# A change to a kernel

A Trainium2 kernel in raw Bass. Each change is traced through the code before it is run; then its result is given, and at the end why.

## The inputs

From the reference program:

~~~python
D_MODEL = 1024
BATCH = 1
SEQ = 512
DEPTH = 1
HEAD_DIM = 64
MIX_WIDTH = D_MODEL
NSA_WIDTH = MIX_WIDTH // 2
DSA_WIDTH = MIX_WIDTH - NSA_WIDTH
NSA_HEADS = NSA_WIDTH // HEAD_DIM
NSA_KV_HEADS = 2
NSA_KV_W = NSA_KV_HEADS * HEAD_DIM
DSA_HEADS = DSA_WIDTH // HEAD_DIM
DSA_KV_HEADS = 2
DSA_KV_W = DSA_KV_HEADS * HEAD_DIM
IDX_HEADS = 4
IDX_DIM = 64
CMP_BLOCK = 32
CMP_STRIDE = 16
CMP_HIDDEN = 256
SEL_BLOCK = 64
SEL_TOPN = 16
WINDOW = 512
DSA_TOPK_MAX = 256
ROPE_THETA = 10000.0
EPS = 1e-6
Q_BLOCK = 128
SEL_Q_BLOCK = 64
NEG = -1e30
FORCE = 1e6
ATTN_SCALE = HEAD_DIM ** -0.5
IN_WIDTHS = (NSA_WIDTH, NSA_KV_W, NSA_KV_W, NSA_KV_W, NSA_KV_W, NSA_KV_W, NSA_KV_W,
             3 * NSA_HEADS, NSA_WIDTH,
             DSA_WIDTH, DSA_KV_W, DSA_KV_W, IDX_HEADS * IDX_DIM, IDX_DIM, IDX_HEADS, DSA_WIDTH)
IN_COLS = sum(IN_WIDTHS)
DEPTH_2 = 2
CTX_LEN = 256
GRID_W = 64
N_MOD = 9
GROUP_W = 256
MIX_W = 4 * GROUP_W
FNET_HEADS = 4
FNET_HD = GROUP_W // FNET_HEADS
def setup_inputs(seed=0):
    out = dict(first_inputs(seed))
    for name, value in second_inputs(seed + 1).items():
        if name != "x":
            out[name + "_2"] = value
    return out
def setup_inputs(seed=0):
    import zlib
    import numpy as np
    out = dict(_drawn_inputs(seed))
    spreads = {}
    factors = {'norm_gain': 8.0,
     'nsa_q_gain': 8.0,
     'nsa_kc_gain': 30.849,
     'nsa_ks_gain': 8.0,
     'nsa_kw_gain': 8.0,
     'cmp_pe_k': 8.0,
     'cmp_k_b1': 29.246,
     'cmp_pe_v': 11.666,
     'cmp_v_b1': 64.0,
     'dsa_q_gain': 8.0,
     'dsa_k_gain': 8.0,
     'ctx_2': 200.0,
     'c_ctx_2': 66.968,
     'g_q_2': 200.0,
     'w_uq_2': 23.048,
     'g_kv_2': 200.0,
     'g_sgu_2': 200.0,
     'b_sgu_2': 200.0,
     's_pool_2': 175.488,
     'g_ffn2_2': 115.296,
     'b_ada_2': 5.333,
     'g_ffn1_2': 8.0,
     'w13_ffn1_2': 5.049,
     'w2_ffn1_2': 5.227,
     'g_mix_2': 19.602,
     'w_fnet_2': 64.0,
     'w_sgu_2': 3.789,
     'w_pool_2': 3.756,
     'w_ukv_2': 8.0}
    for name, (base, spread) in spreads.items():
        noise = np.random.default_rng([zlib.crc32(name.encode()), seed]).standard_normal(out[name].shape)
        drawn = base * np.exp(spread * noise) if base else spread * noise
        out[name] = jnp.asarray(drawn.astype(out[name].dtype))
    for name, factor in factors.items():
        out[name] = (out[name] * factor).astype(out[name].dtype)
    return out
~~~

## The kernel

This version passes the check below. Parts that the changes do not touch are left out, as marked.

~~~python
from contextlib import ExitStack, contextmanager
from itertools import count
import concourse.bass as bass
from concourse import mybir
P = 128
SERIAL = count()
F32 = mybir.dt.float32
F32R = mybir.dt.float32r
ALU = mybir.AluOpType
ACT = mybir.ActivationFunctionType
AX_X = mybir.AxisListType.X
D = 1024
KT = D // P
SEQ = 512
QT = SEQ // P
HD = 64
HEADS = 8
GROUPS = 2
PER_GROUP = HEADS // GROUPS
# ... lines 20 to 22 left out
CMP_PAD = 32
# ... lines 24 to 36 left out
ROW_COLS = _at - 3 * P
ROFF = {n: a - 3 * P for n, a in ROFF.items()}
COL_TILES = [("kc", 0), ("vc", 0), ("qi", 0), ("qi", 2), ("ki", 0), ("ks", 0), ("kw", 0), ("k_d", 0)]
# ... lines 40 to 45 left out
KEY_AT = dict(ks=0, kw=2, k_d=4)
KI_AT, N_KEYS = 6, 7
# ... lines 48 to 51 left out
N_ROT = _at
SCALE = HD ** -0.5
EPS = 1e-6
NEG = -2.0 ** 100
# ... lines 56 to 58 left out
TOK = SEQ + CTX
TT = TOK // P
N_MOD = 9
LAYERS = 2
FF = 2816
FT = FF // P
GW = 256
MH = 4
# ... lines 67 to 79 left out
    def __init__(self, sem, n=0):
        self.sem, self.n = sem, n
# ... lines 82 to 94 left out
    def link(self, ins):
        self.wait(self.mark(ins))
# ... lines 97 to 100 left out
    def sb(self, name, shape, dt=F32):
        return self.ctx.enter_context(self.nc.sbuf_tensor(name, shape, dt))
# ... lines 103 to 114 left out
    def __init__(self, c, sb=None):
# ... lines 116 to 121 left out
        self.rounded = c.tally("w_rounded").sem
# ... lines 123 to 132 left out
        for dst, src in parts:
# ... lines 134 to 151 left out
    c.ident = c.sb("ident", [P, P])
# ... lines 153 to 157 left out
    c.PS = c.ctx.enter_context(nc.psum_tensor("PS", [P, 8, 512], F32))
# ... lines 159 to 173 left out
    def __init__(self, c, sb, n, tag, made=False):
# ... lines 175 to 182 left out
        first, self.made = not self.made, True
# ... lines 184 to 189 left out
    def __init__(self, c, sb, spans, gains, shifts, tag, sq=None):
# ... lines 191 to 263 left out
        self.rounded = c.tally("x_rounded")
# ... lines 265 to 309 left out
def project_rows(c, ring, x, w, col0, n_cols, tiles, out, after=None, beside=None, share=None):
# ... lines 311 to 314 left out
    done = 2 if ring.ahead else 0
# ... lines 316 to 321 left out
    def bank(s, j):
        if first_use:
            return c.PS[:, 4 * (s % 2) + j, 0:256]
        return c.PS[:, 4 * (s % 2) + j // 2, (j % 2) * 256:(j % 2) * 256 + 256]
    with nc.Block() as block:
# ... lines 327 to 390 left out
        def _(pe):
            def products_of(i, k, js):
# ... lines 393 to 395 left out
                for j in js:
                    tok = slice(ts[j] * P, (ts[j] + 1) * P)
# ... lines 398 to 430 left out
def load_first(c, ring, x, dram, after):
    nc = c.nc
    loaded = [c.tally(f"lf_loaded{t}").sem for t in range(QT)]
    gain_in, squared, rooted, scaled, turned, rounded, split = (
        c.tally("lf_" + n).sem for n in ("gain_in", "squared", "rooted", "scaled", "turned", "rounded", "split"))
    with scope(nc) as sb:
        room = c.hT.rearrange("p k n -> p (k n)")
        rows, gain, sq = room[:, 0:QT * D].rearrange("p (t n) -> p t n", t=QT), room[:, QT * D:QT * D + D], room[:, QT * D + D:QT * D + 2 * D]
# ... lines 439 to 497 left out
def project_first(c, sb, ring, x, T, Q, KK, KL, Vx, rows, dram):
# ... lines 499 to 510 left out
    turned, stacked, split_done, key_ones = (c.tally("fp_" + n).sem for n in ("turned", "stacked", "split_done", "key_ones"))
    room = c.hT.rearrange("p k n -> p (k n)")
    X, XS = (room[:, i * 4 * SEQ:(i + 1) * 4 * SEQ].rearrange("p (q n) -> p q n", q=4) for i in range(2))
# ... lines 514 to 530 left out
    with nc.Block() as block:
# ... lines 532 to 547 left out
        def _(act):
            def stack(i):
                for n in tiles(i, rotated):
# ... lines 551 to 553 left out
                    if name in HEAD_AT:
                        at = HEAD_AT[name] + h
# ... lines 556 to 599 left out
        def _(dve):
# ... lines 601 to 627 left out
            def split(i):
                for n in tiles(i, rotated):
# ... lines 630 to 632 left out
                    if name in HEAD_AT:
                        at = HEAD_AT[name] + h
# ... lines 635 to 638 left out
                    else:
                        for g in range(GROUPS):
                            half, at = slice(g * HD, (g + 1) * HD), KEY_AT[name] + g
# ... lines 642 to 657 left out
        def _(pe):
# ... lines 659 to 665 left out
            def rows_of(i, t):
# ... lines 667 to 669 left out
                tok = slice(t * P, (t + 1) * P)
# ... lines 671 to 696 left out
def compress(c, T, KKc, KLc, Vc, dram, share):
    nc = c.nc
    w_in, small_in = c.tally("cmp_w_in"), c.tally("cmp_small_in")
    shifted, added = c.tally("cmp_shifted"), c.tally("cmp_added")
# ... lines 701 to 704 left out
    with scope(nc) as sb:
# ... lines 706 to 712 left out
        S = room[:, 0:4 * SEQ].rearrange("p (i g n) -> p i g n", i=2, g=GROUPS)
# ... lines 714 to 719 left out
        with nc.Block() as block:
# ... lines 721 to 741 left out
            def _(pe):
                pe.wait_ge(added.sem, 5)
# ... lines 744 to 765 left out
            def _(act):
# ... lines 767 to 776 left out
                nc.scalar.activation(kraw[:].rearrange("p g d -> p (g d)"), c.PS[0:CMP_PAD, 4, 0:GROUPS * HD],
                                     ACT.Copy).then_inc(silu_done.sem, 1)
                act.wait_ge(summed.sem, 1)
                nc.scalar.activation(rt[:], ss[:], ACT.Sqrt, bias=c.eps[0:CMP_PAD], scale=1.0 / HD).then_inc(rooted.sem, 1)
                act.wait_ge(kturned.sem, 1)
                nc.scalar.activation(KKc[:].rearrange("p g c -> p (g c)"), c.PS[:, 6, 0:GROUPS * CMP_PAD], ACT.Copy).then_inc(kmoved.sem, 1)
            @block.vector
            def _(dve):
                ch = c.dve.on(dve)
                nc.vector.memset(G, 0.0).then_inc(added.sem, 1)
# ... lines 787 to 789 left out
                dve.wait_ge(added.sem, 1)
                dve.wait_ge(small_in.sem, 16 * 8)
                dve.wait_ge(shifted.sem, 16 * 8)
                for i in range(2):
                    for g in range(GROUPS):
# ... lines 795 to 800 left out
                        last.then_inc(added.sem, 1)
# ... lines 802 to 804 left out
                nc.vector.reduce_sum(ss[:], sq[:], AX_X).then_inc(summed.sem, 1)
# ... lines 806 to 810 left out
                for a in range(2):
                    lo, hi = a * 32, a * 32 + 32
                    last = nc.vector.tensor_tensor(B[:, :, lo:hi], kraw[:, :, 32 - lo:64 - lo],
                                                   sin[:, None, lo:hi].to_broadcast([CMP_PAD, GROUPS, 32]), ALU.mult)
                ch.link(last)
                for a in range(2):
                    last = nc.vector.tensor_tensor(R2[:, :, a, :], A[:], B[:], ALU.add)
                last.then_inc(normed.sem, 1)
                dve.wait_ge(out_done.sem, 2)
                nc.vector.tensor_scalar(Vc[0:CMP_PAD, :, 0:HD], c.PS[0:CMP_PAD, 5, 0:GROUPS * HD].rearrange("p (g d) -> p g d", g=GROUPS),
                                        valid[:], None, ALU.mult)
# ... lines 822 to 828 stand in the diff
    with scope(nc) as sb:
        R = sb("ix_r", [P, 2, SEQ])
        wi = sb("ix_w", [P, QT, IDX_HEADS])
# ... lines 832 to 838 stand in the diff
                    if n >= 4:
                        pe.wait_ge(relu.sem, n - 3)
                    keys = (t + 1) * P
                    tok = slice(t * P, (t + 1) * P)
                    half = slice(HD * (h % 2), HD * (h % 2) + HD)
                    q = HEAD_AT["qi"] + h
                    nc.tensor.matmul(c.PS[:, n % 4, 0:keys], Q[:, q, tok], KK[:, KI_AT, 0:keys], start=True, stop=False)
                    nc.tensor.matmul(c.PS[:, n % 4, 0:keys], Q[half, q, tok], KL[half, KI_AT, 0:keys], start=False, stop=True
                                     ).then_inc(scored.sem, 1)
            @block.scalar
            def _(act):
                for n, (t, h) in enumerate(items):
                    act.wait_ge(scored.sem, n + 1)
                    if n >= 2:
                        act.wait_ge(added.sem, n - 1)
                    keys = (t + 1) * P
                    nc.scalar.activation(R[:, n % 2, 0:keys], c.PS[:, n % 4, 0:keys], ACT.Relu, scale=HD ** -0.5).then_inc(relu.sem, 1)
            @block.vector
# ... lines 857 to 863 stand in the diff
                    prev = tri[:, SEQ - keys:SEQ] if h == 0 else dst
                    dve.wait_ge(relu.sem, n + 1)
                    if h > 0:
                        dve.wait_ge(added.sem, n)
                    nc.vector.scalar_tensor_tensor(dst, R[:, n % 2, 0:keys], wi[:, t, h:h + 1], prev, ALU.mult,
                                                   ALU.add).then_inc(added.sem, 1)
class FirstUnit:
    def __init__(self, t, branch):
        self.t, self.branch = t, branch
        self.tiles = 1 if branch == "cmp" else t + 1
        self.keys = CMP_PAD if branch == "cmp" else (t + 1) * P
# ... lines 875 to 899 stand in the diff
    top = sb("top", [P, 8])
    first, row_first = [0], [0]
    for u in units:
# ... lines 903 to 931 stand in the diff
        def _(pe):
# ... lines 933 to 953 stand in the diff
                u = units[i]
                tok = slice(u.t * P, (u.t + 1) * P)
                heads = slice(u.head0 + PER_GROUP * g, u.head0 + PER_GROUP * (g + 1))
                keys = slice(0, CMP_PAD) if u.branch == "cmp" else slice(kt * P, (kt + 1) * P)
                k_hi, k_lo = (KKc[:, g, keys], KLc[0:68, g, keys]) if u.branch == "cmp" else (KK[:, u.kv + g, keys], KL[0:68, u.kv + g, keys])
                out = c.PS[0:CMP_PAD if u.branch == "cmp" else P, 2 + n % 2, :]
                if n >= 2:
                    pe.wait_ge(expd, n - 1)
# ... lines 962 to 968 stand in the diff
                elif u.branch == "dsa" and u.t > 0:
                    if g == 0 and kt == 0:
                        pe.wait_ge(picked, u.t)
                    mask = chosen_mask[:, sc_at[u.t] + kt * P:sc_at[u.t] + (kt + 1) * P]
                elif kt == u.t:
                    mask = trir[:]
                nc.tensor.matmul(out, k_hi, Q[:, heads, tok], start=True, stop=False)
                if mask is not None:
                    nc.tensor.matmul(out, mask, identr[:, None, :].to_broadcast([P, PER_GROUP, P]), start=False, stop=False)
                nc.tensor.matmul(out, k_lo, QR[0:68, i % 3, PER_GROUP * g:PER_GROUP * (g + 1), :], start=False, stop=True).then_inc(scored, 1)
            def weigh(n):
                i, g, kt = items[n]
                u = units[i]
                pe.wait_ge(expd, n + 1)
                if kt == 0 and i >= 1:
                    pe.wait_ge(kept, GROUPS * (i - 1) + g + 1)
                if u.branch == "cmp":
                    e, v = E[0:CMP_PAD, n % 3, :], Vc[0:CMP_PAD, g, :]
                else:
                    e, v = E[:, n % 3, :], Vx[:, kt, u.kv + g, :]
                nc.tensor.matmul(c.PS[0:66, 4 + g, :], v, e, start=(kt == 0), stop=(kt == u.tiles - 1)).then_inc(weighed, 1)
            def back(i):
# ... lines 991 to 1000 stand in the diff
                    nc.tensor.matmul(c.PS[:, 4 + j % 4, 0:P], c.ident[:], c.ident[:], start=True, stop=True)
                if i >= 1:
                    turn(i - 1)
            for n, (i, g, kt) in enumerate(items):
                score(n)
                if n >= 1:
                    weigh(n - 1)
                m, last = n - first[i], first[i + 1] - first[i]
                if m == 1 and i >= 1:
                    back(i - 1)
                if m == 0 and i + 2 < n_units:
                    turn(i + 2)
                if i + 3 < n_units:
                    k = units[i + 3].row_items
                    for j in range(m * k // last, (m + 1) * k // last):
                        row(i + 3, j)
            weigh(len(items) - 1)
            back(n_units - 1)
        @block.scalar
        def _(act):
            def copy_q(i):
                u = units[i]
                tok = slice(u.t * P, (u.t + 1) * P)
                if i >= 3:
                    act.wait_ge(scored, first[i - 2])
                for half in range(2):
                    last = nc.scalar.activation(QR[0:HD, i % 3, half:HEADS:2, :], Q[half * HD:(half + 1) * HD, u.head0 + half:u.head0 + HEADS:2, tok].bitcast(F32),
                                                ACT.Copy)
                last.then_inc(copied, 1)
            def move(i):
# ... lines 1031 to 1038 stand in the diff
                k = CMP_PAD if u.branch == "cmp" else P
                act.wait_ge(scored, n + 1)
                if n >= 3:
                    act.wait_ge(weighed, n - 2)
                nc.scalar.activation(E[0:k, n % 3, :], c.PS[0:k, 2 + n % 2, :], ACT.Exp, scale=SCALE).then_inc(expd, 1)
            def keep(i, g):
                act.wait_ge(weighed, last_item(i, g) + 1)
# ... lines 1046 to 1052 stand in the diff
            nc.scalar.activation(gates[:], rows[:, :, ROFF["gate"]:ROFF["gate"] + 3 * HEADS], ACT.Sigmoid).then_inc(gated, 1)
            for t in range(QT):
                z = rows[:, t, ROFF["z_n"]:ROFF["z_n"] + D]
                nc.scalar.activation(z, z, ACT.Silu).then_inc(z_ready, 1)
            for i in range(2):
                copy_q(i)
                move(i)
            for n, (i, g, kt) in enumerate(items):
                exp(n)
                if n == first[i] and i >= 1:
                    keep(i - 1, 1)
                if n == last_item(i, 0) + 1:
                    keep(i, 0)
                if n == first[i] and i + 2 < n_units:
                    copy_q(i + 2)
                    move(i + 2)
            keep(n_units - 1, 1)
        @block.gpsimd
        def _(pool):
            steps = [0]
            def done(ins):
                ins.then_inc(added, 1)
# ... lines 1075 to 1081 stand in the diff
                    pool.wait_ge(added, steps[0])
                for g in range(GROUPS):
                    last = nc.gpsimd.tensor_tensor(QR[64:68, i % 3, PER_GROUP * g:PER_GROUP * (g + 1), :],
                                                   Rv[64:68, i % 2, g, None, :].to_broadcast([4, PER_GROUP, P]),
                                                   negeye[64:68, :, None].to_broadcast([4, PER_GROUP, P]), ALU.mult)
                last.then_inc(spread, 1)
                pool.wait_ge(spread, i + 1)
            def add(i):
                u = units[i]
                if u.branch == "cmp":
                    return
                pool.wait_ge(finished, i + 1)
                pool.wait_ge(z_ready, QT)
                at, z_at = (512, ROFF["z_d"]) if u.branch == "dsa" else (0, ROFF["z_n"])
                dst, z = O[:, u.t, at:at + 512], rows[:, u.t, z_at:z_at + 512]
# ... lines 1097 to 1099 left out
                else:
                    done(nc.gpsimd.tensor_tensor(dst, dst, new, ALU.add))
                    pool.wait_ge(added, steps[0])
                if u.branch == "win":
                    done(nc.gpsimd.tensor_tensor(dst, dst, z, ALU.mult))
            for i in range(2):
                spread_max(i)
            for i in range(n_units):
                if i + 2 < n_units:
                    spread_max(i + 2)
                if i >= 1:
                    add(i - 1)
            add(n_units - 1)
# ... lines 1113 to 1138 stand in the diff
                ch.link(nc.vector.max(top[:], s))
                ch.link(nc.vector.match_replace(s, top[:], s, TAKEN))
                if r == TOPK // 8 - 1:
                    nc.vector.tensor_scalar(chosen_mask[:, sc_at[t]:sc_at[t] + (t + 1) * P], s, TAKEN_LIMIT, NEG,
                                            ALU.is_ge, ALU.mult).then_inc(picked, 1)
            def finish(i):
                u = units[i]
                dve.wait_ge(backed, i + 1)
                ps = c.PS[:, 6:8, 0:4 * 66].rearrange("p g (h d) -> p g h d", h=PER_GROUP)
                f = co[:, i % 2, :].rearrange("p (g h) -> p g h", g=GROUPS)
                ch.link(nc.vector.reciprocal(f, ps[:, :, :, HD]))
                if u.gate is not None:
                    if i == 0:
                        dve.wait_ge(gated, 1)
                    gate = gates[:, u.t].rearrange("p (g h b) -> p g h b", g=GROUPS, b=3)[:, :, :, u.gate]
                    ch.link(nc.vector.tensor_tensor(f, f, gate, ALU.mult))
                if u.branch == "cmp":
                    dst = O[:, u.t, 0:512].rearrange("p (g h d) -> p g h d", g=GROUPS, h=PER_GROUP)
                else:
                    if i >= 2:
                        dve.wait_ge(added, adds[i - 2])
                    dst = tmp[:, i % 2].rearrange("p (g h) d -> p g h d", g=GROUPS)
                for g in range(GROUPS):
                    last = nc.vector.tensor_tensor(dst[:, g], ps[:, g, :, 0:HD], f[:, g, :, None].to_broadcast([P, PER_GROUP, HD]), ALU.mult)
                last.then_inc(finished, 1)
            adds = []
# ... lines 1165 to 1187 stand in the diff
    def __init__(self, q, k, v, mask, group, at, scale, needs=0):
        self.q, self.k, self.v, self.mask, self.group, self.at, self.scale = q, k, v, mask, group, at, scale
        self.needs = needs
        self.keys = P * len(v)
        self.pieces = [(a, min(4, len(v) - a)) for a in range(0, len(v), 4)]
def attend(c, sb, tag, units, s_banks, pt_banks, out_banks, finish, between=None, chosen=None, share=None):
    nc = c.nc
    names = ["scored", "masked", "expd", "turned", "weighed", "drained"]
    scored, masked, expd, turned, weighed, drained = (c.tally("at_" + x) for x in names)
    b = {t: t.n for t in (scored, masked, expd, turned, weighed, drained)}
    moved = [c.tally("at_moved_even"), c.tally("at_moved_odd")]
    bm = [t.n for t in moved]
    most = max(u.keys for u in units)
    S = sb("at_s_" + tag, [P, 2, most])
# ... lines 1202 to 1205 left out
    first = [0]
# ... lines 1207 to 1212 left out
    with nc.Block() as block:
# ... lines 1214 to 1219 left out
        def _(pe):
            def score(i):
# ... lines 1222 to 1227 left out
                last.then_inc(scored.sem, 1)
            def turn(p):
                i, a, n = pieces[p]
                pe.wait_ge(expd.sem, b[expd] + i + 1)
                if p >= NPT:
                    pe.wait_ge(moved[(p - NPT) % 2].sem, bm[(p - NPT) % 2] + (p - NPT) // 2 + 1)
# ... lines 1234 to 1236 left out
                last.then_inc(turned.sem, 1)
            def weigh(p):
                i, a, n = pieces[p]
                u = units[i]
                pe.wait_ge(moved[p % 2].sem, bm[p % 2] + p // 2 + 1)
# ... lines 1242 to 1244 left out
                bank = out_banks[u.group % n_out]
# ... lines 1246 to 1249 left out
                last.then_inc(weighed.sem, 1)
# ... lines 1251 to 1286 left out
        def _(dve):
            ch = c.dve.on(dve)
            def mask(i):
# ... lines 1290 to 1335 left out
def project_cols(c, ring, x, w, tiles, spans, drain, after=None, wide=None, refill=None):
# ... lines 1337 to 1340 left out
    done = 2 if ring.ahead else 0
# ... lines 1342 to 1346 left out
    def ps(s, j, n, width):
# ... lines 1348 to 1430 left out
def turn_rows(c, tiles, n_tok_tiles, out, ring=None, refill=None):
    nc = c.nc
    turned, rounded, split = c.tally("tr_turned"), c.tally("tr_rounded"), c.tally("tr_split")
    b = {t: t.n for t in (turned, rounded, split)}
    items = [(j, a, min(a + 4, n_tok_tiles)) for j in range(len(tiles)) for a in range(0, n_tok_tiles, 4)]
    with nc.Block() as block:
# ... lines 1437 to 1450 left out
        def _(act):
            for n, (j, a, e) in enumerate(items):
                dst = out(j, a * P, e * P)
# ... lines 1454 to 1459 left out
        def _(dve):
            for n, (j, a, e) in enumerate(items):
                dst = out(j, a * P, e * P)
# ... lines 1463 to 1476 left out
class Ada:
# ... lines 1478 to 1486 left out
        self.silu_done, self.done = c.tally("cond_silu").sem, c.tally("ada_done").sem
        self.loaded = [c.tally(f"ada_loaded{i}").sem for i in range(self.SLOTS)]
        self.at = 0
        self.stages = 0
    def load_small(self, sp):
        for dst, src in self.small:
            sp.dma_start(dst, src).then_inc(self.small_in, 16)
class AdaShare:
    def __init__(self, ada, s, bufs, product, shares, finish, earlier=None):
# ... lines 1496 to 1499 left out
        self.first = ada.at
# ... lines 1501 to 1511 left out
    def load(self, sp, i):
        ada = self.ada
        for n in self.of(i):
            if n >= ada.SLOTS:
                sp.wait_ge(ada.done, n - ada.SLOTS + 1)
            sp.dma_start(self.bufs[n % ada.SLOTS], ada.w[n]).then_inc(ada.loaded[n % ada.SLOTS], 16)
    def vector(self, dve, ch, i):
        ada, nc = self.ada, self.ada.nc
        for n in self.of(i):
# ... lines 1521 to 1524 left out
            if n > self.first:
                dve.wait_ge(ada.done, n)
# ... lines 1527 to 1531 left out
            dot.then_inc(ada.done, 1)
    def finish(self, dve, ch, some=None):
# ... lines 1534 to 1538 left out
        dve.wait_ge(ada.done, max(l * N_MOD * KT + (m + 1) * KT for l, m in which))
        mods = [(l, v, m) for l, m in which for v in range(2)]
        at = lambda l, v, m: ada.c.mod[:, l, v, m * KT:(m + 1) * KT]
# ... lines 1542 to 1551 left out
def first_block(c, dram):
    nc = c.nc
    O = c.hT.rearrange("p k n -> p (k n)")[:, 0:QT * D].rearrange("p (t n) -> p t n", t=QT)
    with scope(nc) as sb1:
        rows = sb1("first_rows", [P, QT, ROW_COLS])
        Vx = sb1("first_v", [P, QT, 6, 66])
        T = sb1("cmp_t", [P, 2, SEQ])
        Q, KK, KL = sb1("Q", [P, N_ROT, SEQ], F32R), sb1("KK", [P, N_KEYS, SEQ], F32R), sb1("KL", [P, N_KEYS, SEQ], F32R)
        with scope(nc) as sb:
            ring = Ring(c, sb)
            x = Operand(c, sb, SEQ, "b1", made=True)
            load_first(c, ring, x, dram, first_step(ring, dram["w_in"]))
            project_first(c, sb, ring, x, T, Q, KK, KL, Vx, rows, dram)
        with scope(nc) as sb2:
            KKc, KLc = sb2("KKc", [P, GROUPS, CMP_PAD], F32R), sb2("KLc", [P, GROUPS, CMP_PAD], F32R)
            Vc = sb2("Vc", [CMP_PAD, GROUPS, 66])
            s_c, room = sb2("ada_s", [P, 2, D]), sb2("ada_room", [P, 3, D])
            share = AdaShare(c.ada, s_c, [room[:, 0], room[:, 1]], room[:, 2], [2] * 8, [(0, 0), (0, 1)])
            compress(c, T, KKc, KLc, Vc, dram, share)
# ... lines 1571 to 1579 stand in the diff
        self.rows = sb("refill", [P, 2, TT, 2 * P])
        self.src = [dram["x"].rearrange("(t p) n -> p t n", p=P), dram["ctx"].rearrange("(t p) n -> p t n", p=P)]
        self.loaded = [c.tally(f"rf_loaded{i}").sem for i in range(2)]
        self.turned, self.moved = c.tally("rf_turned").sem, c.tally("rf_moved").sem
    def load(self, sp, i):
        if i >= 2:
            sp.wait_ge(self.turned, 3 * (i - 1))
        for src, a, e in ((self.src[0], 0, QT), (self.src[1], QT, TT)):
            sp.dma_start(self.rows[:, i % 2, a:e, :], src[:, :, i * 2 * P:(i + 1) * 2 * P]).then_inc(self.loaded[i % 2], 16)
    def items(self, i):
# ... lines 1590 to 1592 left out
    def bank(self, n):
        return self.c.PS[:, 2 * (n % 4) + 1, :]
    def tensor(self, pe, i, s):
        pe.wait_ge(self.loaded[i % 2], 32 * (i // 2 + 1))
        for n, blocks in self.items(i):
            if n >= 4:
                pe.wait_ge(self.moved, n - 3)
# ... lines 1600 to 1602 left out
            last.then_inc(self.turned, 1)
    def scalar(self, act, i):
        for n, blocks in self.items(i):
            act.wait_ge(self.turned, n + 1)
            q = n % 3
            if q < 2:
                dst, src = self.c.hT[:, 2 * i + q, 0:SEQ], self.bank(n)
            else:
                dst, src = self.c.hT[:, 2 * i:2 * i + 2, SEQ:TOK], self.bank(n).rearrange("p (j n) -> p j n", j=2)
            self.c.nc.scalar.activation(dst, src, ACT.Copy).then_inc(self.moved, 1)
    def wait(self, dve, i):
        dve.wait_ge(self.moved, 3 * i + 3)
def first_out(c, ring, dram, after):
    nc = c.nc
    O = c.hT.rearrange("p k n -> p (k n)")[:, 0:QT * D].rearrange("p (t n) -> p t n", t=QT)
    with scope(nc) as sb:
# ... lines 1619 to 1623 left out
        def drain(dve, ch, d, n, ps):
            return nc.vector.tensor_tensor(c.hT[:, d, 0:SEQ], ps, c.hT[:, d, 0:SEQ], ALU.add)
        project_cols(c, ring, x, dram["w_out"], ALL_TILES, [(0, SEQ)], drain, after, refill=refill)
# ... lines 1627 to 1632 left out
class Deferred(Operand):
# ... lines 1634 to 1639 left out
        self.ready, self.rounded = c.tally("x_ready"), c.tally("x_rounded")
        self.squared, self.added = c.tally("n_squared"), c.tally("n_added")
# ... lines 1642 to 1647 left out
    def scalar(self, act, meanwhile):
# ... lines 1649 to 1651 left out
        for k in range(KT):
            for (a, e), g in zip(self.spans, self.gains):
                last = nc.scalar.activation(self.hi[:, k, a:e], self.c.hT[:, k, a:e], ACT.Identity, scale=g[:, k:k + 1])
            last.then_inc(self.rounded.sem, 1)
# ... lines 1656 to 1693 left out
def ffn(c, sb, ring, x, w13, w2, gates, spans, tag, after=None, shares=None, finish=(), soon=None):
# ... lines 1695 to 1729 left out
    share = None
    if shares:
        room = x.sq.rearrange("p a n -> p (a n)")
        share = AdaShare(c.ada, sb("ada_s", [P, 2, D]), [room[:, 0:D], room[:, D:2 * D]], room[:, 2 * D:3 * D], shares, finish)
# ... lines 1734 to 1894 left out
        for dst, src in self.pairs:
# ... lines 1896 to 1900 left out
REST_TILES = [(OFF_F, P), (OFF_F + P, P), (OFF_P, P), (OFF_P + P, P)]
ALL_TILES = [(d * P, P) for d in range(KT)]
def mix_layer(c, ring, l, dram, after):
    nc = c.nc
    last = l == LAYERS - 1
# ... lines 1906 to 1909 left out
    with scope(nc) as sbm:
        mixf = sbm("mixf", [P, KT, n_out])
        with scope(nc) as sbo:
# ... lines 1913 to 1917 left out
            rows = sbo("sgu_rows", [P, TT, 2 * GW])
# ... lines 1919 to 1922 left out
            with scope(nc) as sbx:
# ... lines 1924 to 1926 left out
                kv = kv_tiles(dram, l)
# ... lines 1928 to 1957 left out
class Latent:
    SIZE = 4 * MH * QKW + 2 * MH * 64 + 2 * SEQ
    def __init__(self, c, l, room, dram):
        n = 2 * MH * QKW
        at = [0, n, 2 * n, 2 * n + 2 * MH * 64, 2 * n + 2 * MH * 64 + SEQ]
# ... lines 1963 to 1982 left out
        for rows, y, spans, rank, gain, sq, inv, banks in self.jobs:
# ... lines 1984 to 1987 left out
        for rows, y, spans, rank, gain, sq, inv, banks in self.jobs:
# ... lines 1989 to 1995 left out
        for m, (rows, y, spans, rank, gain, sq, inv, banks) in enumerate(self.jobs):
# ... lines 1997 to 2003 left out
        for m, (rows, y, spans, rank, gain, sq, inv, banks) in enumerate(self.jobs):
# ... lines 2005 to 2014 left out
def attention_mixer(c, l, spans, cqT, ckvT, krT, mixf, dram, gt, latent):
    nc = c.nc
    n_out = spans[-1][1]
    with scope(nc) as sb:
# ... lines 2019 to 2034 left out
        with scope(nc) as tmp:
# ... lines 2036 to 2039 left out
            with nc.Block() as block:
# ... lines 2041 to 2044 left out
                def _(pe):
                    loads.wait(pe)
                    for i, (what, h, n, a, e) in enumerate(items):
                        if i >= 6:
                            pe.wait_ge(taken.sem, t0 + i - 5)
                        bank = c.PS[:, i % 6, :]
# ... lines 2051 to 2065 left out
                def _(dve):
# ... lines 2067 to 2073 left out
                    for i, (what, h, n, a, e) in enumerate(items):
                        bank = c.PS[:, i % 6, :]
# ... lines 2076 to 2094 left out
        units, groups = [], []
# ... lines 2096 to 2173 left out
        self.S = [sb("pool_s%d" % w, [P, 2 if w < 8 else 1, ZL]) for w in (2, 4, 8, 16)]
# ... lines 2175 to 2190 left out
        for i, S in enumerate(self.S):
# ... lines 2192 to 2228 left out
        self.c, self.n_tt, self.rows, self.mixf = c, n_tt, rows, mixf
# ... lines 2230 to 2296 left out
def finish_output(c, dram, out):
    nc = c.nc
    g_in, stored = c.tally("final_gain_in"), c.tally("stored")
    squared, paired, summed, rooted, scaled, turned = (c.tally("o_" + x) for x in ("squared", "paired", "summed", "rooted", "scaled", "turned"))
    moved = [c.tally("o_moved_even"), c.tally("o_moved_odd")]
# ... lines 2302 to 2306 left out
        rows = sb("o_rows", [P, QT, D])
# ... lines 2308 to 2418 left out
    cmp_neg = np.where(seen, 0.0, NEG)
    cmp_neg[:, N_CMP:] = -2.0 ** 97
    neg_eye = np.zeros((P, PER_GROUP))
    neg_eye[HD:HD + 4] = -np.eye(4)
    cmp_valid = (np.arange(CMP_PAD) < N_CMP)[:, None]
    tri = np.zeros((P, SEQ), f)
# ... lines 2425 to 2444 left out
        for at, length in zip(Z_AT, (SEQ, CTX)):
# ... lines 2446 to 2471 left out
    first = [OFF[n] + h * HD + np.arange(P) % (HD if n == "ki" else P) for n, h in COL_TILES]
# ... lines 2473 to 2501 left out
    dram = {n[3:-5]: nc.dram_tensor(n, a.shape, F32, kind="ExternalInput").ap() for n, a in arrays.items()}
# ... lines 2503 to 2506 left out
~~~

## The check

Each version is built for the chip and then run in the instruction-level simulator with its race detector on. The run must end, and the outputs must be finite and agree with the reference within bounds. A version can fail by a data race, a semaphore race, a deadlock, NaN or inf, wrong values, a read of memory that it has not written, or a refusal by the build. The simulator fills memory that was never written with NaN and refuses most reads of bytes that still belong to an earlier tile.

## Change 1, to the kernel above

~~~diff
--- before.py
+++ after.py
@@ -822,7 +822,7 @@
                 dve.wait_ge(kmoved.sem, 1)
                 ch.link(nc.vector.tensor_tensor(KLc[0:HD].rearrange("p g c -> p (g c)"), c.PS[0:HD, 6, 0:GROUPS * CMP_PAD],
                                                 KKc[0:HD].rearrange("p g c -> p (g c)").bitcast(F32), ALU.subtract))
-def index_scores(c, rows, Q, KK, KL, scores, tri, sc_at, dram):
+def index_scores(c, rows, Q, KK, KL, scores, tri, tabs, sc_at, dram):
     nc = c.nc
     tri_in, scored, relu, added = (c.tally("ix_" + x) for x in ("tri_in", "scored", "relu", "added"))
     items = [(t, h) for t in range(1, QT) for h in range(IDX_HEADS)]
@@ -832,7 +832,8 @@
         with nc.Block() as block:
             @block.sync
             def _(sp):
-                sp.dma_start(tri[:], dram["tri"]).then_inc(tri_in.sem, 16)
+                for dst, name in ((tri, "tri"), (tabs[0], "neg_eye"), (tabs[1], "cmp_neg")):
+                    sp.dma_start(dst[:], dram[name]).then_inc(tri_in.sem, 16)
             @block.tensor
             def _(pe):
                 for n, (t, h) in enumerate(items):
@@ -857,7 +858,7 @@
             def _(dve):
                 ch = c.dve.on(dve)
                 ch.link(nc.vector.tensor_scalar(wi[:], rows[:, :, ROFF["wi"]:ROFF["wi"] + IDX_HEADS], IDX_HEADS ** -0.5, None, ALU.mult))
-                dve.wait_ge(tri_in.sem, 16)
+                dve.wait_ge(tri_in.sem, 48)
                 for n, (t, h) in enumerate(items):
                     keys = (t + 1) * P
                     dst = scores[:, sc_at[t]:sc_at[t] + keys]
@@ -875,25 +876,25 @@
         self.head0 = HEAD_AT["q_d"] if branch == "dsa" else HEAD_AT["q_n"]
         self.kv = dict(cmp=None, sel=0, win=2, dsa=4)[branch]
         self.gate = dict(cmp=0, sel=1, win=2, dsa=None)[branch]
-        self.row_items = 1 if branch == "cmp" else HEADS
-def attend_first(c, sb, rows, O, Q, KK, KL, KKc, KLc, Vx, Vc, scores, sc_at, tri, dram, share):
+        self.per_row = HEADS if branch == "cmp" else min(PER_GROUP, 512 // self.keys)
+        self.row_items = HEADS // self.per_row
+def attend_first(c, sb, rows, O, Q, KK, KL, KKc, KLc, Vx, Vc, scores, sc_at, tri, tabs, dram, share):
     nc = c.nc
     units = [FirstUnit(t, b) for t in range(QT - 1, -1, -1) for b in ("cmp", "sel", "win")] + [FirstUnit(t, "dsa") for t in range(QT)]
     n_units = len(units)
     rounds_at = [3, 8, 8, 2, 6, 6, 2, 4, 4, 1, 2, 2]
     rounds = [(t, r) for t in range(1, QT) for r in range(TOPK // 8)]
-    names = ("rowed", "maxed", "turned", "moved", "copied", "spread", "scored", "expd", "weighed", "kept", "backed", "finished", "added", "tabs", "rounded", "gated", "z_ready", "picked")
-    rowed, maxed, turned, moved, copied, spread, scored, expd, weighed, kept, backed, finished, added, tabs, rounded, gated, z_ready, picked = (
+    names = ("rowed", "maxed", "turned", "moved", "copied", "spread", "scored", "expd", "weighed", "kept", "backed", "finished", "added", "rounded", "gated", "z_ready", "picked")
+    rowed, maxed, turned, moved, copied, spread, scored, expd, weighed, kept, backed, finished, added, rounded, gated, z_ready, picked = (
         c.tally("af_" + x).sem for x in names)
     QR = sb("qr", [P, 3, HEADS, P], F32R)
     Rv = sb("row_max_t", [P, 2, GROUPS, P])
     Mx = sb("row_max", [P, 3, GROUPS, 68])
     E = sb("exp_t", [P, 3, 512])
     OT = sb("o_turned", [66, GROUPS, 512])
-    Sc = sb("cmp_rows", [P, HEADS, CMP_PAD])
-    negeye = sb("neg_eye", [P, PER_GROUP])
+    negeye, cneg = tabs
     identr, trir = sb("ident_r", [P, P], F32R), sb("tri_r", [P, P], F32R)
-    cneg, cnegr = sb("cmp_neg", [P, QT, CMP_PAD]), sb("cmp_neg_r", [P, QT, CMP_PAD], F32R)
+    cnegr = sb("cmp_neg_r", [P, QT, CMP_PAD], F32R)
     chosen_mask = sb("chosen", [P, 9 * P], F32R)
     gates = sb("gates", [P, QT, 3 * HEADS])
     co, tmp = sb("co", [P, 2, HEADS]), sb("o_tmp", [P, 2, HEADS, HD])
@@ -903,29 +904,14 @@
         first.append(first[-1] + GROUPS * u.tiles)
         row_first.append(row_first[-1] + u.row_items)
     items = [(i, g, kt) for i, u in enumerate(units) for g in range(GROUPS) for kt in range(u.tiles)]
-    rows_of = [[("row", i, j) for j in range(u.row_items)] for i, u in enumerate(units)] + 3 * [[]]
-    order = rows_of[0] + rows_of[1] + [("max", 0, 0)] + rows_of[2] + [("max", 1, 0)]
-    for i in range(n_units - 2):
-        order += [("max", i + 2, 0)] + rows_of[i + 3]
-    place = {x: n for n, x in enumerate(order)}
-    def bank(kind, i, j=0):
-        return place[kind, i, j] % 2
-    def wait_bank(pe, kind, i, j=0):
-        n = place[kind, i, j]
-        if n < 2:
-            return
-        what, ip, jp = order[n - 2]
-        if what == "row":
-            pe.wait_ge(maxed, row_first[ip] + jp + 1)
-        else:
-            pe.wait_ge(moved, ip + 1)
+    def wait_bank(pe, n):
+        if n >= 2:
+            pe.wait_ge(maxed, n - 1)
     def last_item(i, g):
         return first[i] + (g + 1) * units[i].tiles - 1
     with nc.Block() as block:
         @block.sync
         def _(sp):
-            sp.dma_start(negeye[:], dram["neg_eye"]).then_inc(tabs, 16)
-            sp.dma_start(cneg[:], dram["cmp_neg"]).then_inc(tabs, 16)
             ring = Ring(c)
             ring.load_ahead(sp, c.step, cols_step(ring, dram["w_out"], ALL_TILES))
         @block.tensor
@@ -933,21 +919,30 @@
             def row(i, j):
                 u = units[i]
                 tok = slice(u.t * P, (u.t + 1) * P)
-                wait_bank(pe, "row", i, j)
-                b = bank("row", i, j)
+                n = row_first[i] + j
+                wait_bank(pe, n)
+                heads = range(j * u.per_row, (j + 1) * u.per_row)
+                ps = c.PS[:, n % 2, 0:u.per_row * u.keys].rearrange("p (h k) -> p h k", h=u.per_row)
+                for at, h in enumerate(heads):
+                    keys = KKc[:, h // PER_GROUP, :] if u.branch == "cmp" else KK[:, u.kv + h // PER_GROUP, 0:u.keys]
+                    nc.tensor.matmul(ps[:, at, :], Q[:, u.head0 + h, tok], keys, start=(at == 0), stop=False, skip_group_check=True)
                 if u.branch == "cmp":
-                    for h in range(HEADS):
-                        last = nc.tensor.matmul(c.PS[:, b, h * CMP_PAD:(h + 1) * CMP_PAD], Q[:, u.head0 + h, tok], KKc[:, h // PER_GROUP, :],
-                                                start=True, stop=True)
+                    out, mask = ps, cnegr[:, u.t, None, :].to_broadcast([P, HEADS, CMP_PAD])
+                elif u.branch == "dsa" and u.t > 0:
+                    if j == 0:
+                        pe.wait_ge(picked, u.t)
+                    out, mask = ps[:, 0, :], chosen_mask[:, sc_at[u.t]:sc_at[u.t] + u.keys]
+                    if u.per_row > 1:
+                        out, mask = ps, mask[:, None, :].to_broadcast([P, u.per_row, u.keys])
                 else:
-                    last = nc.tensor.matmul(c.PS[:, b, 0:u.keys], Q[:, u.head0 + j, tok], KK[:, u.kv + j // PER_GROUP, 0:u.keys],
-                                            start=True, stop=True)
-                last.then_inc(rowed, 1)
+                    out, mask = ps[:, :, u.t * P:], trir[:, None, :].to_broadcast([P, u.per_row, P])
+                nc.tensor.matmul(out, identr[:], mask, start=False, stop=True, skip_group_check=True).then_inc(rowed, 1)
             def turn(i):
-                wait_bank(pe, "max", i)
                 pe.wait_ge(maxed, row_first[i + 1])
+                if i >= 2:
+                    pe.wait_ge(finished, i - 1)
                 for g in range(GROUPS):
-                    last = nc.tensor.transpose(c.PS[0:68, bank("max", i), g * P:(g + 1) * P], Mx[:, i % 3, g, :], c.ident[:])
+                    last = nc.tensor.transpose(c.PS[0:68, 6 + g, 3 * P:4 * P], Mx[:, i % 3, g, :], c.ident[:])
                 last.then_inc(turned, 1)
             def score(n):
                 i, g, kt = items[n]
@@ -962,7 +957,6 @@
                 if g == 0 and kt == 0:
                     pe.wait_ge(copied, i + 1)
                     pe.wait_ge(spread, i + 1)
-                    pe.wait_ge(rounded, 1)
                 mask = None
                 if u.branch == "cmp":
                     mask = cnegr[:, u.t, :]
@@ -991,10 +985,12 @@
                 pe.wait_ge(kept, GROUPS * (i + 1))
                 if i >= 1:
                     pe.wait_ge(finished, i)
+                pe.wait_ge(moved, min(i + 4, n_units))
                 for g in range(GROUPS):
                     for h in range(PER_GROUP):
                         last = nc.tensor.transpose(c.PS[:, 6 + g, h * 66:(h + 1) * 66], OT[:, g, h * P:(h + 1) * P], c.ident[0:66, 0:66])
                 last.then_inc(backed, 1)
+            pe.wait_ge(rounded, 1)
             for i in range(3):
                 for j in range(units[i].row_items):
                     row(i, j)
@@ -1031,8 +1027,7 @@
                 act.wait_ge(turned, i + 1)
                 if i >= 2:
                     act.wait_ge(spread, i - 1)
-                nc.scalar.activation(Rv[64:68, i % 2, :, :], c.PS[64:68, bank("max", i), 0:GROUPS * P].rearrange("p (g q) -> p g q", g=GROUPS),
-                                     ACT.Copy).then_inc(moved, 1)
+                nc.scalar.activation(Rv[64:68, i % 2, :, :], c.PS[64:68, 6:8, 3 * P:4 * P], ACT.Copy).then_inc(moved, 1)
             def exp(n):
                 i, g, kt = items[n]
                 u = units[i]
@@ -1046,7 +1041,6 @@
                 if i >= 1:
                     act.wait_ge(backed, i)
                 nc.scalar.activation(OT[:, g, :], c.PS[0:66, 4 + g, :], ACT.Copy).then_inc(kept, 1)
-            act.wait_ge(tabs, 32)
             nc.scalar.activation(identr[:], c.ident[:], ACT.Copy)
             nc.scalar.activation(trir[:], tri[:, SEQ - P:SEQ], ACT.Copy)
             nc.scalar.activation(cnegr[:], cneg[:], ACT.Copy).then_inc(rounded, 1)
@@ -1075,7 +1069,6 @@
                 steps[0] += 1
             def spread_max(i):
                 pool.wait_ge(moved, i + 1)
-                pool.wait_ge(tabs, 32)
                 if i >= 3:
                     pool.wait_ge(scored, first[i - 2])
                 if steps[0]:
@@ -1113,26 +1106,22 @@
         @block.vector
         def _(dve):
             ch = c.dve.on(dve)
-            def maxes(i, some=None):
+            def maxes(i, some=None, after={}):
                 u = units[i]
                 if i >= 3:
                     dve.wait_ge(turned, i - 2)
                 for j in some or range(u.row_items):
-                    dve.wait_ge(rowed, row_first[i] + j + 1)
-                    ps = c.PS[:, bank("row", i, j), 0:u.keys]
+                    n = row_first[i] + j
+                    dve.wait_ge(rowed, n + 1)
+                    ps = c.PS[:, n % 2, 0:u.per_row * u.keys].rearrange("p (h k) -> p h k", h=u.per_row)
                     if u.branch == "cmp":
-                        ps = c.PS[:, bank("row", i, j), 0:HEADS * CMP_PAD].rearrange("p (h c) -> p h c", h=HEADS)
-                        ch.link(nc.vector.tensor_tensor(Sc[:], ps, cneg[:, u.t, None, :].to_broadcast([P, HEADS, CMP_PAD]), ALU.add))
-                        nc.vector.reduce_max(Mx[:, i % 3, :, 64:68], Sc[:].rearrange("p (g h) c -> p g h c", g=GROUPS), AX_X).then_inc(maxed, 1)
-                        continue
-                    if u.branch == "dsa" and u.t > 0:
-                        if j == 0:
-                            dve.wait_ge(picked, u.t)
-                        mask = chosen_mask[:, sc_at[u.t]:sc_at[u.t] + u.keys].bitcast(F32)
+                        ps, dst = ps.rearrange("p (g h) k -> p g h k", g=GROUPS), Mx[:, i % 3, :, 64:68]
                     else:
-                        mask = tri[:, SEQ - u.keys:SEQ]
-                    at = Mx[:, i % 3, j // PER_GROUP, 64 + j % PER_GROUP:65 + j % PER_GROUP]
-                    nc.vector.tensor_tensor_reduce(ps, ps, mask, 1.0, -3e38, ALU.add, ALU.max, at).then_inc(maxed, 1)
+                        h = j * u.per_row
+                        dst = Mx[:, i % 3, h // PER_GROUP, 64 + h % PER_GROUP:64 + h % PER_GROUP + u.per_row]
+                    nc.vector.reduce_max(dst, ps, AX_X).then_inc(maxed, 1)
+                    for m in after.get(j, ()):
+                        topk(m)
             def topk(n):
                 t, r = rounds[n]
                 s = scores[:, sc_at[t]:sc_at[t] + (t + 1) * P]
@@ -1165,23 +1154,25 @@
             for u in units:
                 adds.append((adds[-1] if adds else 0) + dict(cmp=0, sel=1, win=2, dsa=1)[u.branch])
             ch.link(nc.vector.memset(Mx[:], 0.0))
-            dve.wait_ge(tabs, 32)
             for i in range(3):
                 maxes(i)
             done = 0
             for i in range(n_units):
                 k = units[i + 3].row_items if i + 3 < n_units else 0
                 early = k // (first[i + 1] - first[i])
+                mine = list(range(done, done + rounds_at[i])) if i < len(rounds_at) else []
+                done += len(mine)
                 if early:
                     maxes(i + 3, range(early))
                 if i >= 1:
                     finish(i - 1)
-                if k > early:
-                    maxes(i + 3, range(early, k))
-                if i < len(rounds_at):
-                    for n in range(done, done + rounds_at[i]):
-                        topk(n)
-                    done += rounds_at[i]
+                left = range(early, k)
+                after = {j: mine[q * len(mine) // len(left):(q + 1) * len(mine) // len(left)] for q, j in enumerate(left)}
+                if left:
+                    maxes(i + 3, left, after)
+                else:
+                    for m in mine:
+                        topk(m)
             finish(n_units - 1)
             share.finish(dve, ch)
 class Unit:
@@ -1571,9 +1562,10 @@
             tri = sb2("tri_mask", [P, SEQ])
             sc_at = {1: 0, 2: 2 * P, 3: 5 * P}
             scores = sb2("scores", [P, 9 * P])
-            index_scores(c, rows, Q, KK, KL, scores, tri, sc_at, dram)
+            tabs = sb2("neg_eye", [P, PER_GROUP]), sb2("cmp_neg", [P, QT, CMP_PAD])
+            index_scores(c, rows, Q, KK, KL, scores, tri, tabs, sc_at, dram)
             with scope(nc) as sb:
-                attend_first(c, sb, rows, O, Q, KK, KL, KKc, KLc, Vx, Vc, scores, sc_at, tri, dram, share)
+                attend_first(c, sb, rows, O, Q, KK, KL, KKc, KLc, Vx, Vc, scores, sc_at, tri, tabs, dram, share)
 class Refill:
     def __init__(self, c, sb, dram):
         self.c = c
~~~

### Trace

1. The diff in order.
- `index_scores`: new argument `tabs`; the sync engine loads `tri`, `neg_eye` and `cmp_neg`, each adding 16 to `tri_in`; the DVE wait goes from 16 to 48.
- `FirstUnit`: `per_row` is new; `row_items = HEADS // per_row`.
- `attend_first` header: the `tabs` semaphore and `Sc` go; `negeye, cneg = tabs`.
- `place`/`order`/`bank` go; rows alternate over PSUM banks 0 and 1 by `n % 2`, with `wait_bank` on `maxed`.
- `row`: several heads per bank, mask added by a matmul with `identr`.
- `turn`: output moves to banks 6 and 7, columns 384 to 511, with a new wait on `finished`.
- `score` loses `wait_ge(rounded, 1)`; PE gains it at its start.
- `back` gains a wait on `moved`.
- `move` reads banks 6 and 7.
- ACT and Pool lose their `tabs` waits.
- DVE `maxes` becomes a plain reduce; `topk` rounds are interleaved with it.
- `first_block`: `tabs` allocated in `sb2`.

2. Loads. Three DMAs give 3 × 16 = 48, and DVE waits for 48, the full count, so no partial sum can pass. Could ACT read `cneg` or Pool read `negeye` before they land? The DVE program of the `index_scores` block cannot end before 48, and `attend_first` opens a later block. `tri` already reaches ACT's `trir` copy across that same boundary. The block's closing code is not printed; the printed structure puts the new tables on the same footing as `tri`.

3. Shapes of `row`. For cmp, `keys` is 32 and `per_row` 8, so 256 columns and one row item. For sel at t=3, `keys` is 512, `per_row` min(4, 1) = 1, so 8 items. At t=2, 384 keys give 1; at t=1, 256 keys give 2 and 4 items; at t=0, 128 keys give 4 and 2 items. The widest is 512 fp32, one bank, as the Trainium skill's PSUM page requires. The first matmul starts the bank with `start=(at == 0)`; later heads find their bits clear and overwrite, and the mask matmul then adds. This is the idiom of `first_mm` on the first matmul of a bank with disjoint columns. The operands `identr`, `cnegr`, `trir` and `chosen_mask` are all F32R, as Q and KK are. `identr` and its siblings are written by ACT before `rounded` rises, and PE waits for `rounded` first; ACT issues those copies before anything that waits for PE. That closes.

4. `wait_bank(n)` for n ≥ 2 waits `maxed >= n - 1`, the completion of the reduce of row n-2, which used the same bank. Row 2 waits for 1, row 9 for 8. The numbering is `row_first[i] + j` on both engines, so the banks agree.

5. Prologue on PE. Units 0, 1 and 2 are cmp, sel and win at t=3, with 1, 8 and 8 items. For i=0 row 0 is issued. For i=1 rows 1 to 8 are issued, then `turn(0)`; for i=2 rows 9 to 16, then `turn(1)`. `turn(0)` and `turn(1)` skip the new wait because i < 2. `turn(0)` waits `maxed >= row_first[1]` = 1, supplied by DVE's `maxes(0)`. Both transposes land in banks 6 and 7, columns 384 to 511.

6. The prologue also issues `nc.tensor.matmul(c.PS[:, 4 + j % 4, 0:P], c.ident[:], c.ident[:], ...)` inside the j loop. At i=2, j=2 and j=3 these write banks 6 and 7. ACT's `move(0)` reads `c.PS[64:68, 6:8, 3 * P:4 * P]` after `turned >= 1`. Does anything make the j=2 matmul wait for `moved`? The rows beside it wait only for `maxed`, which DVE raises without consulting ACT. The columns differ, but the skill's PSUM rule goes by bank and quadrant, and partitions 64 to 67 lie in the third quadrant, which a 128-partition output covers. So a bank conflict is possible here, depending on when ACT reads.

7. Main loop, n = 0: (i, g, kt) = (0, 0, 0). `score(0)` needs `copied >= 1` and `spread >= 1`; ACT's `copy_q(0)`, `move(0)` and Pool's `spread_max(0)` supply them. m = 0, so `turn(2)` is issued, since 0 + 2 < n_units.

8. `turn(2)` holds `if i >= 2: pe.wait_ge(finished, i - 1)`, so it waits `finished >= 1`. Who raises `finished`? The printed increment is in DVE's `finish(i)`, `last.then_inc(finished, 1)`, so the value 1 means `finish(0)` is complete. `finish(0)` opens with `dve.wait_ge(backed, 1)`. `backed` rises on the last transpose of `back(i)`, so 1 needs `back(0)`.

9. Where is `back(0)` issued? PE runs `if m == 1 and i >= 1: back(i - 1)`, so `back(0)` comes at i = 1, m = 1. Unit 0 is cmp with one tile and two groups, so items 0 and 1 belong to it, and unit 1's second item is n = 3. `turn(2)` is at n = 0. PE's waits stop its own instruction stream, and the only pull-ahead the Trainium skill's TensorE page gives is for LDWEIGHTS, while matmuls stay in program order. Therefore `back(0)` cannot pass `turn(2)`.

10. Could another source raise `finished` earlier? The semaphore is a new `af_finished` tally, used with absolute counts: `back(i)` already waits `finished >= i`, and Pool's `add(i)` waits i + 1. Both fit one increment per unit starting from 0. Pool only waits on it. So the cycle is closed: PE at `turn(2)` waits for DVE's `finish(0)`, which waits for PE's `back(0)`, which lies behind `turn(2)`.

11. A general trip confirms it. `turn(i + 2)` in unit i asks for `finished >= i + 1`, while the backs issued by then reach only unit i - 2. The demand is two units ahead for every i, not only the first.

12. The other new wait, `back(i)` on `moved >= min(i + 4, n_units)`, asks for `move(i + 3)`. `turn(i + 3)` is issued in unit i + 1 at m = 0, before `back(i)` at m = 1, and ACT issues that `move` at `n == first[i + 1]`. Taken alone this closes. At the end, min gives n_units, which is met by the last move.

13. Removed waits on DVE: the `picked` wait for the mask is now on PE in `row`. The interleaved `topk` assigns `mine` by slices that cover its whole list over `left`, so every round is issued, and in the same order. For i=0, k is 1 (unit 3 is cmp) and `early` is 1 // 2 = 0, so `left` has one entry carrying all three rounds.

14. Two faults stand. The bank conflict of step 6 depends on the overlap of ACT's read with the warm-up matmuls. The cycle of steps 8 to 10 is met on every schedule at the first trip of the main loop. The forecast is a hang on PE at `turn(2)`, with the bank conflict as the second possibility.

Verdict before the run: it deadlocks (chance of passing: 3 in 100).

### Result

The version failed with a data race.

~~~text
PsumBankConflict: PSUM bank conflict (core 0): PE WRITE(PS) and the earlier Activation READ(PS) both use PSUM bank 6, partitions 64-95, and nothing orders them: the earlier instruction is Activation instruction #117 and engine PE is only synchronized with Activation instructions through #109.
Prior Instruction I-3180 : ACT Activation wait:S[af_turned]>=1 out=[dt.float32@row_max_t_45_set+32768:[[512, 4], [1, 256]]] in=[dt.float32@PS_set+265600:[[4096, 4], [512, 2], [1, 128]], 0, 1, 0] func=ActivationFunctionType.Copy  update:S[af_moved]++1
Current Instruction I-2252 :  PE Matmult out=[dt.float32@PS_set+3072:[[4096, 128], [1, 128]]] in=[dt.float32@ident_set:[[128, 128], [1, 128]], dt.float32@ident_set:[[128, 128], [1, 128]]] start_tensor_calc=True stop_tensor_calc=True tile_size=(128, 128) tile_position=(0, 0) 
~~~

## Trying a fix

Step 6 found it: bank 6, partitions 64-95, I-2252 against I-3180. `turn(1)` and `turn(2)` equally lack a wait on `moved` before overwriting. The cycle of steps 8 to 11 remains behind it. The warm-up needs other banks; `turn` needs both counts right.

~~~diff
--- before.py
+++ after.py
@@ -940,6 +940,8 @@
             def turn(i):
                 pe.wait_ge(maxed, row_first[i + 1])
-                if i >= 2:
-                    pe.wait_ge(finished, i - 1)
+                if i >= 1:
+                    pe.wait_ge(moved, i)
+                if i >= 4:
+                    pe.wait_ge(finished, i - 3)
                 for g in range(GROUPS):
                     last = nc.tensor.transpose(c.PS[0:68, 6 + g, 3 * P:4 * P], Mx[:, i % 3, g, :], c.ident[:])
@@ -995,5 +997,5 @@
                 for j in range(units[i].row_items):
                     row(i, j)
-                    nc.tensor.matmul(c.PS[:, 4 + j % 4, 0:P], c.ident[:], c.ident[:], start=True, stop=True)
+                    nc.tensor.matmul(c.PS[:, 4 + j % 2, 0:P], c.ident[:], c.ident[:], start=True, stop=True)
                 if i >= 1:
                     turn(i - 1)
~~~

Warm-ups stay in banks 4 and 5, which nobody reads before the first `keep`. `turn(i)` follows `back(i - 4)`, so `finished >= i - 3` covers every earlier DVE reader, and `moved >= i` covers `move(i - 1)`, which ACT reaches without a later PE instruction. `back` already waits for `move(i + 3)`, so DVE and ACT reads alternate. The risk is a fault in the rewritten rows or the omitted lines that the first one hid. Chance of passing: 88 in 100.

The patched version passed the check.

The run confirms that the two edits together pass, with the races and the cycle gone; it was not run on a chip, and neither hunk was tested alone. The patch cures the fault. For i >= 4 `moved >= i` adds nothing, since `back(i - 4)`, issued before it, already waited for that count. PE now holds `turn(1)` until ACT has passed the sigmoid, the Silu instructions and `move(0)`. The change's row packing and table loads stay.

## Why change 1 failed

The deciding rule, in the message and the Trainium skill's PSUM page, goes by bank and quadrant, so different columns do not help. Row waits reach only DVE, through `maxed`. In the earlier passing kernel the warm-up line was the same, but `turn` used banks 0 and 1 under `wait_bank`, so ACT was not reading bank 6 then.

The cycle has its own rule: a wait may ask only for a count whose producers do not depend on instructions behind it in the same engine's stream. `turn(i)` is issued in unit i - 2, after `back(i - 4)`, so `finished >= i - 3` is the most that it may ask, and it covers every earlier DVE read of banks 6 and 7.

A chip would be harmed when the two accesses overlap: that page reports `PSUM_COLLISION` and mostly wrong data for the reader.

The trace in hindsight. Step 14 went wrong: "The bank conflict of step 6 depends on the overlap of ACT's read with the warm-up matmuls." Step 6 had found the pair and no ordering, but its closing words, "depending on when ACT reads", already made the same error. The race detector needs only a missing order, as "nothing orders them" says, so this fault was as certain as the hang. It also stands earlier: the warm-up loop precedes `for n, (i, g, kt) in enumerate(items)`, where `turn(2)` is first issued. Comparing those positions in PE's program would have ranked them.

Step 6 also omitted j = 6 and 7, and step 5 let `turn(1)` skip its wait without testing it against `move(0)`.

The cycle of steps 8 to 11 holds in the code but was not reached in the run. The patched version lacks it: its `finished` wait starts at `turn(4)`, issued in unit 2 and asking for 1, which `back(0)`, issued in unit 1, allows.

To carry over. When a change moves a buffer to other PSUM banks, list every instruction that still touches those banks, warm-up matmuls included, and for each pair on different engines that shares a bank and quadrant find the wait, or the chain of waits, that orders it. Rank an unordered pair by its place in the instruction stream, not by whether the timings would overlap.
